# A change to a kernel

A Trainium2 kernel in raw Bass for eight cores. Each change is traced through the code before it is run; then its result is given, and at the end why.

## The inputs

From the reference program:

~~~python
D_MODEL = 1024
BATCH = 2
SEQ = 8192
DEPTH = 1
GRID_W = 64
CTX_LEN = 256
HEAD_DIM = 64
N_Q_HEADS = 8
N_KV_HEADS = 2
GQA_GROUP = N_Q_HEADS // N_KV_HEADS
WINDOW = 128
BLOCK = 128
ROPE_BASE = 10000.0
ROPE_PAIRS = HEAD_DIM // 4
N_GMLP_GROUPS = 8
GMLP_GROUP_DIM = 64
GMLP_WIDTH = N_GMLP_GROUPS * GMLP_GROUP_DIM
CHUNK = 128
FFN_HIDDEN = ((8 * D_MODEL // 3 + 255) // 256) * 256
Q_W = N_Q_HEADS * HEAD_DIM
KV_W = N_KV_HEADS * HEAD_DIM
IN_SPLITS = (Q_W, Q_W + KV_W, Q_W + 2 * KV_W, Q_W + 2 * KV_W + GMLP_WIDTH,
             Q_W + 2 * KV_W + 2 * GMLP_WIDTH, Q_W + 2 * KV_W + 2 * GMLP_WIDTH + D_MODEL)
IN_W = Q_W + 2 * KV_W + 2 * GMLP_WIDTH + 2 * D_MODEL
LN_EPS = 1e-5
NEG_INF = -1e30
DEEPNORM_ALPHA = (2 * DEPTH) ** 0.25
DEEPNORM_BETA = (8 * DEPTH) ** -0.25
kernel_name = 'hybrid_window_gqa_gmlp_dit_block'
def setup_inputs(seed: int = 0) -> dict:
    key = jax.random.key(seed)
    ks = jax.random.split(key, 21)
    f32 = jnp.float32
    def nrm(k, shape, s):
        return jax.random.normal(k, shape, f32) * s
    return {
        'x': nrm(ks[0], (BATCH, SEQ, D_MODEL), 1.0),
        'c': nrm(ks[1], (BATCH, D_MODEL), 1.0),
        'ctx': nrm(ks[2], (BATCH, CTX_LEN, D_MODEL), 1.0),
        'c_ctx': nrm(ks[3], (D_MODEL,), 1.0),
        'w_ada': nrm(ks[4], (DEPTH, D_MODEL, 6 * D_MODEL), 0.5 * D_MODEL ** -0.5),
        'b_ada': nrm(ks[5], (DEPTH, 6 * D_MODEL), 0.02),
        'w_in': nrm(ks[6], (DEPTH, D_MODEL, IN_W), D_MODEL ** -0.5),
        'attn_sink': nrm(ks[7], (DEPTH, N_Q_HEADS), 0.5),
        'gmlp_ln_g': 1.0 + nrm(ks[8], (DEPTH, GMLP_WIDTH), 0.02),
        'gmlp_ln_b': nrm(ks[9], (DEPTH, GMLP_WIDTH), 0.02),
        'w_spatial': nrm(ks[10], (DEPTH, N_GMLP_GROUPS, CHUNK, CHUNK), CHUNK ** -0.5),
        'b_spatial': 1.0 + nrm(ks[11], (DEPTH, N_GMLP_GROUPS, CHUNK), 0.02),
        'w_branch_a': nrm(ks[12], (DEPTH, Q_W, D_MODEL), Q_W ** -0.5),
        'w_branch_b': nrm(ks[13], (DEPTH, GMLP_WIDTH, D_MODEL), GMLP_WIDTH ** -0.5),
        'w_out': nrm(ks[14], (DEPTH, D_MODEL, D_MODEL), DEEPNORM_BETA * D_MODEL ** -0.5),
        'ln1_g': 1.0 + nrm(ks[15], (DEPTH, D_MODEL), 0.02),
        'ln1_b': nrm(ks[16], (DEPTH, D_MODEL), 0.02),
        'w_ffn_in': nrm(ks[17], (DEPTH, D_MODEL, 2 * FFN_HIDDEN), D_MODEL ** -0.5),
        'w_ffn_out': nrm(ks[18], (DEPTH, FFN_HIDDEN, D_MODEL), DEEPNORM_BETA * FFN_HIDDEN ** -0.5),
        'ln2_g': 1.0 + nrm(ks[19], (DEPTH, D_MODEL), 0.02),
        'ln2_b': nrm(ks[20], (DEPTH, D_MODEL), 0.02),
    }
~~~

## The kernel

This version passes the check below. Parts that the changes do not touch are left out, as marked.

~~~python
import numpy as np
from contextlib import ExitStack
import concourse.bass as bass
import concourse.mybir as mybir
from concourse.bass_utils import run_bass_kernel_spmd
F32 = mybir.dt.float32
BF16 = mybir.dt.bfloat16
AF = mybir.ActivationFunctionType
ALU = mybir.AluOpType
NCORES = 8
D = 1024
T = 2048
NT = 16
TH = 2304
NTH = 18
CTX = 256
FFH = 2816
NF = 22
FG = 2
NR = NF // FG
ALPHA = 2.0 ** 0.25
EPS = 1e-5
SEQ = 8192
IN_SPLITS = (512, 640, 768, 1280, 1792, 2816, 3840)
DEBUG_STOP = None
class Sched:
    ENG = ('pe', 'act', 'dve', 'pool', 'sp')
    def __init__(self):
        self.q = {e: [] for e in self.ENG}
        self.cnt = {e: 0 for e in self.ENG}
        self.waited = {e: {} for e in self.ENG}
        self.dmacnt = {}
    def _resolve(self, eng, deps):
        ws = []
        stack = [deps]
# ... lines 36 to 44 left out
        for (p, t) in flat:
            if self.waited[eng].get(p, 0) >= t:
                continue
            self.waited[eng][p] = t
            ws.append((p, t))
        return ws
    def op(self, eng, fn, deps=(), sig=True):
        ws = self._resolve(eng, deps)
        tick = None
        if sig:
            self.cnt[eng] += 1
            tick = (eng, self.cnt[eng])
        self.q[eng].append((ws, fn, eng if sig else None, 1))
        return tick
    def dma(self, eng, fn, key, deps=()):
        ws = self._resolve(eng, deps)
        self.dmacnt[key] = self.dmacnt.get(key, 0) + 16
        self.q[eng].append((ws, fn, 'dma:' + key, 16))
        return ('dma:' + key, self.dmacnt[key])
    def barrier(self):
        ticks = [(e, c) for e, c in self.cnt.items() if c > 0]
        ticks += [('dma:' + k, c) for k, c in self.dmacnt.items()]
        for e in self.ENG:
            ws = self._resolve(e, ticks)
            if ws:
                self.q[e].append((ws, None, None, 0))
    def emit(self, nc, es):
        sems = {}
        for e in self.ENG:
            sems[e] = es.enter_context(nc.semaphore("s_" + e))
        for k in self.dmacnt:
            sems['dma:' + k] = es.enter_context(nc.semaphore("d_" + k))
        block = es.enter_context(nc.Block())
        reg = {'pe': block.tensor, 'act': block.scalar, 'dve': block.vector,
               'pool': block.gpsimd, 'sp': block.sync}
        for e in self.ENG:
            items = self.q[e]
            def body(engine, items=items):
                for (ws, fn, sigkey, inc) in items:
                    for (p, t) in ws:
                        engine.wait_ge(sems[p], t)
                    if fn is None:
                        continue
                    ins = fn(engine)
                    if sigkey is not None:
                        ins.then_inc(sems[sigkey], inc)
            reg[e](body)
class Arena:
    def __init__(self, nc, es, nbytes):
        self.t = es.enter_context(nc.sbuf_tensor("arena", [128, nbytes // 2], BF16))
        self.nbytes = nbytes
        self.top = 0
        self.marks = {}
# ... lines 98 to 115 left out
def run_pipeline(stages, n_items, hook=None):
    K = len(stages)
    for it in range(n_items + K - 1):
        for k in reversed(range(K)):
            i = it - k
            if 0 <= i < n_items:
                stages[k](i)
        if hook is not None:
            hook(it)
def build_nc(debug_stop=None):
    nc = bass.Bass("TRN2", target_bir_lowering=False)
    es = ExitStack()
    S = Sched()
    def din(name, shape):
        return nc.dram_tensor(name, list(shape), F32, kind="ExternalInput").ap()
# ... lines 131 to 157 left out
    out_d = nc.dram_tensor("out", [T, D], F32, kind="ExternalOutput").ap()
    xmid_d = nc.dram_tensor("xmid_d", [T, D], F32).ap()
    dbg = {}
    ARENA_BYTES = 212736
    A = Arena(nc, es, ARENA_BYTES)
    bank = es.enter_context(nc.psum_tensor("bank", [128, 8 * 512], F32))
    def bk(i):
        return bank[:, i * 512:(i + 1) * 512]
    def bk2(i):
        return bank[:, i * 512:(i + 2) * 512]
    def bkb(i):
        return bk(i).bitcast(BF16)
# ... lines 170 to 185 left out
    CONST_END = A.top
    RA = A.top
    hT, _, nbA = A.alloc(BF16, [8, TH])
    RB = A.top
    RB_SIZE = 64 * 1024
    A.top = RB + RB_SIZE
    RC = A.top
    RC_SIZE = 36 * 1024
    A.top = RC + RC_SIZE
    RD = A.top
    RD_SIZE = 32 * 1024
    A.top = RD + RD_SIZE
    RE = A.top
    RE_SIZE = ARENA_BYTES - RE
    assert RE_SIZE >= 24 * 1024, RE_SIZE
    o = RB
    qT, _, nb = A.alloc(BF16, [4, T], at=o); o += nb
    guT, _, nb = A.alloc(BF16, [4, T], at=o); o += nb
    vn, _, nb = A.alloc(BF16, [NT, 512], at=o); o += nb
    RK = o
    kT, _, nb = A.alloc(BF16, [TH], at=o); o += nb
    kcT, _, nb = A.alloc(BF16, [CTX], at=o); o += nb
    vaug, _, nb = A.alloc(BF16, [NTH, 2, 66], at=o); o += nb
    vcaug, _, nb = A.alloc(BF16, [2, 2, 66], at=o); o += nb
    RB_END = o
    assert RK == RB + 48 * 1024 and o <= RB + RB_SIZE, (o - RB)
    yaT, ybT, h2T = qT, guT, hT
    def sp_load(dst, src, key='const', deps=()):
        return S.dma('sp', lambda e, dst=dst, src=src: e.dma_start(out=dst, in_=src), key, deps)
    def pool_cast_load(dst, src, key, deps=()):
        return S.dma('pool', lambda e, dst=dst, src=src: e.dma_start(out=dst, in_=src, max_dma_last_dim=4096), key, deps)
    def flat(ap):
        return ap.rearrange('p a b -> p (a b)')
    def colpos(ti):
        return {0: 2048, NT + 1: 2176}.get(ti, (ti - 1) * 128)
    o = RC
    wqk, _, nb = A.alloc(BF16, [5, 8, 128], at=o); o += nb
    wu, _, nb = A.alloc(BF16, [4, 8, 128], at=o); o += nb
    wvvb, _, nb = A.alloc(BF16, [8, 640], at=o); o += nb
    hcT, _, nb = A.alloc(BF16, [8, CTX], at=o); o += nb
    scb, _, nb = A.alloc(BF16, [8, 128], at=o); o += nb
    wst, _, nb = A.alloc(BF16, [8, 128], at=o); o += nb
    assert o <= RC + RC_SIZE, (o - RC)
    wring0 = [A.alloc(BF16, [8, 512], at=RB + i * 8192)[0] for i in range(4)]
    xin = [A.alloc(F32, [D], at=RD + i * 4096)[0] for i in range(4)]
    ropet = [A.alloc(F32, [2, 512], at=RD + 20 * 1024 + i * 4096)[0] for i in range(2)]
    rt1 = [A.alloc(F32, [512], at=RD + 28 * 1024 + i * 2048)[0] for i in range(2)]
    cvec_f, _, _ = A.alloc(F32, [16], at=RE)
    badac, _, _ = A.alloc(F32, [64], at=RE + 64)
    g1bc, _, nb = A.alloc(F32, [1024], at=RE + 384)
    RE_FREE = RE + 384 + nb
    wring1 = [A.alloc(BF16, [8, 512], at=RE_FREE + i * 8192)[0] for i in range(2)]
    gvb = [A.alloc(F32, [512], at=RE_FREE + 16 * 1024 + i * 2048)[0] for i in range(2)]
    xnh = [A.alloc(BF16, [D], at=at)[0] for at in (
        RD + 16 * 1024, RD + 18 * 1024, RE_FREE + 20 * 1024, RE_FREE + 22 * 1024)]
    rt2 = [A.alloc(F32, [512], at=RB_END + i * 2048)[0] for i in range(2)]
    qraw = [A.alloc(BF16, [512], at=RB_END + 4096)[0], qraw1]
    assert RB_END + 5120 <= RB + RB_SIZE and RE_FREE + 24 * 1024 <= ARENA_BYTES
    groups = [[('x', 1 + 4 * g + i) for i in range(4)] for g in range(4)]
    groups.append([('x', 0), ('x', NT + 1), ('c', 0), ('c', 1)])
    t_cvec = sp_load(cvec_f, cvec, 'cvec')
    t_badac = sp_load(badac, badac_d, 'badac')
    t_ident = pool_cast_load(ident, ident_d, 'ident')
    xin_free = [None] * 4
    t_x = {}
    def x_load(g, i, deps=()):
        kindt, ti = groups[g][i]
        src = xh if kindt == 'x' else ctxb
        t_x[(g, i)] = S.dma('sp', lambda e, i=i, src=src, ti=ti: e.dma_start(out=xin[i], in_=src[ti * 128:(ti + 1) * 128, :]),
                            'xin%d' % i, deps=[xin_free[i], deps])
    for i in range(4):
        x_load(0, i)
    t_wada0 = {}
    for blk in (0, 2, 1, 3):
        t_wada0[blk] = pool_cast_load(flat(wring0[blk]), wada[blk], 'wada_e%d' % blk)
    t_m2 = S.op('pool', lambda e: e.memset(neghalf, -0.5))
    t_m3 = S.op('pool', lambda e: e.memset(epst, EPS))
    t_vones = S.op('pool', lambda e: e.memset(vaug[:, :, :, 64:66], 1.0))
    t_vcones = S.op('pool', lambda e: e.memset(vcaug[:, :, :, 64:66], 1.0))
    rope_free = [None, None]
    t_rope = [None] * 5
    def rope_load(g, deps=()):
        n_ = 512 if g < 4 else 256
        sp_load(ropet[g % 2][:, 0, 0:n_], ropec_d[:, g * 512:g * 512 + n_], 'rope%d' % (g % 2), deps=[rope_free[g % 2], deps])
        t_rope[g] = sp_load(ropet[g % 2][:, 1, 0:n_], ropes_d[:, g * 512:g * 512 + n_], 'rope%d' % (g % 2))
    t_wqk, t_wu = [None] * 5, [None] * 4
    first = [('u', 0), ('u', 1), ('q', 0), ('u', 2), ('q', 1), ('u', 3), ('q', 2), ('q', 3), ('q', 4)]
    for kd, m in first:
        if kd == 'u':
            t_wu[m] = pool_cast_load(flat(wu[:, m]), wu_d[m], 'wu%d' % m)
        else:
            t_wqk[m] = pool_cast_load(flat(wqk[:, m]), wqk_d[m], 'wqk%d' % m)
        if (kd, m) == ('q', 0):
            t_perm = pool_cast_load(perm, perm_d, 'perm')
    t_wvvb = pool_cast_load(flat(wvvb), wvvb_d, 'wvvb')
    T_CONST, t_gb = [t_m2], []
    def cb_load():
        for dst, src in ((flat(wst), wst_d), (glbb, glb_d), (flat(masks), masks_d)):
            T_CONST.append(pool_cast_load(dst, src, 'cb'))
    def sp_consts():
        t_gb.append(sp_load(g1bc, badabc_d[:, 0:1024], 'g1b'))
        t_gb.append(sp_load(g2bc, badabc_d[:, 1024:2048], 'g2b'))
        for dst, src in ((bsbc, bsbc_d), (esink, esink_d), (glgc, glgc_d)):
            T_CONST.append(sp_load(dst, src))
    rope_load(0, t_wada0[3])
    t_sc = S.op('act', lambda e: e.activation(out=sc, in_=cvec_f, func=AF.Silu), deps=[t_cvec])
    t_scb = S.op('pool', lambda e: e.tensor_copy(out=scb, in_=sc[:, 0:8].unsqueeze(2).to_broadcast([128, 8, 128])),
                 deps=[t_sc])
    colkind = {0: 0, 1: 0, 2: 1, 3: 1, 6: 2, 7: 2, 8: 3, 9: 3}
    bcform = {4: (0, 0), 5: (0, 1), 10: (1, 0), 11: (1, 1)}
    t_g = {}
    modc4 = modc.rearrange('p (a b c) -> p a b c', a=4, b=8)
    fb_free = [None] * 8
    def mod_mm(blk, wb_, t_w, pm, t_bank):
        kind = colkind[blk]
        t_l = None
        for s in range(4):
            col = (kind * 8 + (blk % 2) * 4 + s) * 2
            for k in range(8):
                t_l = S.op('pe', lambda e, k=k, s=s, col=col, wb_=wb_, pm=pm: e.matmul(
                    pm[:, col:col + 2], lhsT=wb_[:, k, s * 128:(s + 1) * 128], rhs=sc[:, k:16:8],
                    start=(k == 0), stop=(k == 7)), deps=[t_w, t_sc, t_bank] if k == 0 else (),
                    sig=(k == 7 and s == 3))
        return t_l
    def mod_out(blk, pm, t_mm):
        kind = colkind[blk]
        lo = (kind * 8 + (blk % 2) * 4) * 2
        hi = lo + 8
        t0_ = S.op('dve', lambda e: e.tensor_tensor(out=modc[:, lo:hi], in0=pm[:, lo:hi], in1=badac[:, lo:hi], op=ALU.add),
                   deps=[t_mm, t_badac])
        if kind in (1, 3):
            t0_ = S.op('dve', lambda e: e.tensor_scalar(out=modc[:, lo:hi], in0=modc[:, lo:hi], scalar1=1.0,
                                                        scalar2=None, op0=ALU.add), deps=[t0_])
        return t0_
    def mcol(kind, chunk, which):
        return modc4[:, kind, chunk, which:which + 1]
    dq = {'blocks': [4, 5, 6, 7, 8, 9], 'issued': [], 'n_issued': 0, 'n_done': 0}
    ring1_free = [None, None]
    t_modc23 = []
    def p0_issue():
        if dq['n_issued'] >= len(dq['blocks']):
            return
        blk = dq['blocks'][dq['n_issued']]
        slot = dq['n_issued'] % 2
        dq['n_issued'] += 1
        t_w = pool_cast_load(flat(wring1[slot]), wada[blk], 'wada_d%d' % slot, deps=[ring1_free[slot]])
        dq['issued'].append((blk, slot, t_w))
    def p0_compute(bank):
        blk, slot, t_w = dq['issued'][dq['n_done']]
        dq['n_done'] += 1
        wb_ = wring1[slot]
        pb = bk(bank)
        if blk in colkind:
            ring1_free[slot] = t_mm = mod_mm(blk, wb_, t_w, pb, fb_free[bank])
            t_e = mod_out(blk, pb, t_mm)
            t_modc23.append(t_e)
        else:
            which, half = bcform[blk]
            for k in range(8):
                t_mm = S.op('pe', lambda e, k=k, pb=pb, wb_=wb_: e.matmul(
                    pb, lhsT=scb[:, k, :], rhs=wb_[:, k, :], start=(k == 0), stop=(k == 7)),
                    deps=[t_w, t_scb, fb_free[bank]] if k == 0 else (), sig=(k == 7))
            ring1_free[slot] = t_mm
            dst = (g1bc if which == 0 else g2bc)[:, half * 512:(half + 1) * 512]
            t_e = S.op('dve', lambda e, dst=dst, pb=pb: e.tensor_tensor(out=dst, in0=pb, in1=dst, op=ALU.add),
                       deps=[t_mm, t_gb[which]])
            t_g[(which, half)] = t_e
        fb_free[bank] = t_e
    ln = [dict(ag=[None] * 4, xn=[None] * 4) for _ in groups]
    xnh_free = [None] * 4
    mv_free = [None] * 4
    t_hT = [[None] * 8 for _ in groups]
    def ln_stats(g, i):
        st = stt[:, i]
        mv = mvr[:, i]
        S.op('dve', lambda e: e.bn_stats(out=st[:, 0:6], in_=xin[i][:, 0:512]), deps=[t_x[(g, i)], mv_free[i]], sig=False)
        t1 = S.op('dve', lambda e: e.bn_stats(out=st[:, 6:12], in_=xin[i][:, 512:1024]))
        ln[g]['ag'][i] = S.op('dve', lambda e: e.bn_aggr(out=mv[:, 0:2], in_=st[:, 0:12]), deps=[t1])
    def ln_rstd(g):
        t1 = S.op('pool', lambda e: e.tensor_scalar(out=mvr[:, 0:4, 4:5], in0=mvr[:, 0:4, 1:2], scalar1=EPS, scalar2=None,
                                                    op0=ALU.add), deps=ln[g]['ag'])
        t2 = S.op('pool', lambda e: e.tensor_tensor(out=mvr[:, 0:4, 2:3], in0=mvr[:, 0:4, 4:5],
                                                    in1=neghalf[:, 0:4].unsqueeze(2), op=ALU.pow), deps=[t1, t_m2])
        ln[g]['rs'] = S.op('dve', lambda e: e.scalar_tensor_tensor(
            out=mvr[:, 0:4, 3:4], in0=mvr[:, 0:4, 0:1], scalar=-1.0, in1=mvr[:, 0:4, 2:3], op0=ALU.mult, op1=ALU.mult),
            deps=[t2])
    def ln_norm(g, i):
        mv = mvr[:, i]
        t_n = S.op('act', lambda e, mv=mv: e.activation(out=xnh[i], in_=xin[i], func=AF.Identity, scale=mv[:, 2:3], bias=mv[:, 3:4]),
                   deps=[ln[g]['rs'], xnh_free[i]])
        ln[g]['xn'][i] = t_n
        xin_free[i] = t_n
        mv_free[i] = t_n
        if g + 1 < len(groups):
            x_load(g + 1, i, t_wada0[3])
    def tp_view(bank, half):
        return bkb(bank)[:, half * 512:(half + 1) * 512]
    def ln_turn(g, chunks, banks):
        for i in range(4):
            for n, c in enumerate(chunks):
                t_tr = S.op('pe', lambda e, c=c, i=i, dst=tp_view(banks[n // 2], n % 2)[:, i * 128:(i + 1) * 128]: e.transpose(
                    dst, xnh[i][:, c * 128:(c + 1) * 128], ident),
                    deps=([fb_free[b_] for b_ in banks] + [t_ident] if i == 0 else []) + [ln[g]['xn'][i]] if n == 0 else (),
                    sig=(n == len(chunks) - 1))
            if chunks[-1] == 7:
                xnh_free[i] = t_tr
        ln[g][('tr', chunks[0])] = t_tr
    def ln_out(g, chunks, banks, t_mod):
        t_tr = ln[g][('tr', chunks[0])]
        for n, c in enumerate(chunks):
            src = tp_view(banks[n // 2], n % 2)
            eng = 'dve' if (c // 2) % 2 == 0 else 'act'
            parts = [(hT[:, c, g * 512:(g + 1) * 512], src, 0)] if g < 4 else [
                (hT[:, c, 2048:2304], src[:, 0:256], 0), (hcT[:, c, :], src[:, 256:512], 1)]
            for dst, sr, which in parts:
                if eng == 'act':
                    t_e = S.op('act', lambda e, dst=dst, sr=sr, c=c, which=which: e.activation(
                        out=dst, in_=sr, func=AF.Identity, scale=mcol(1, c, which), bias=mcol(0, c, which)),
                        deps=[t_tr, t_mod[c // 4]])
                else:
                    t_e = S.op('dve', lambda e, dst=dst, sr=sr, c=c, which=which: e.tensor_scalar(
                        out=dst, in0=sr, scalar1=mcol(1, c, which), scalar2=mcol(0, c, which), op0=ALU.mult, op1=ALU.add),
                        deps=[t_tr, t_mod[c // 4]])
            fb_free[banks[n // 2]] = t_hT[g][c] = t_e
    qraw_free = [None, None]
    rt_free = [None, None]
    t_qg = [[] for _ in range(4)]
    t_kg = [None] * 5
    t_gu = [[] for _ in range(4)]
    gvb_free = [None, None]
    t_v = [None] * NTH
    t_vc = [None] * 2
    t_vn = [None] * NT
    cnt = {'qk': 0, 'u': 0}
    qk_open = []
    v_open = []
    def qk_mm(m, g, pairs=((0, 1), (2, 1))):
        i = cnt['qk']; cnt['qk'] += 1
        b0, b1 = pairs[i % 2]
        n_ = 512 if g < 4 else 256
        pq = bk(b0)[:, 0:n_]
        for k in range(8):
            t_mm = S.op('pe', lambda e, k=k, pq=pq, m=m, rhs=hT[:, k, g * 512:g * 512 + n_]: e.matmul(
                pq, lhsT=wqk[:, m, k, :], rhs=rhs, start=(k == 0), stop=(k == 7)),
                deps=[t_wqk[m], fb_free[b0], t_hT[g][k]] if k == 0 else [t_hT[g][k]], sig=(k == 7))
        r = i % 2
        t_raw = S.op('act', lambda e, dst=qraw[r][:, 0:n_], pq=pq: e.activation(out=dst, in_=pq, func=AF.Copy),
                     deps=[t_mm, qraw_free[r]])
        qk_open.append((m, g, n_, b0, b1, r, t_mm, t_raw))
    def qk_rope():
        m, g, n_, b0, b1, r, t_mm, t_raw = qk_open.pop(0)
        pq, ps_ = bk(b0)[:, 0:n_], bk(b1)[:, 0:n_]
        t_pm = S.op('pe', lambda e, ps_=ps_, src=qraw[r][:, 0:n_]: e.matmul(ps_, lhsT=perm, rhs=src, start=True, stop=True),
                    deps=[t_raw, t_perm, fb_free[b1]])
        qraw_free[r] = t_pm
        rp = ropet[g % 2]
        t_1 = S.op('dve', lambda e, dst=rt1[r][:, 0:n_], pq=pq, rp=rp, n_=n_: e.tensor_tensor(
            out=dst, in0=pq, in1=rp[:, 0, 0:n_], op=ALU.mult), deps=[t_mm, t_raw, t_rope[g], rt_free[r]])
        t_2 = S.op('dve', lambda e, dst=rt2[r][:, 0:n_], ps_=ps_, rp=rp, n_=n_: e.tensor_tensor(
            out=dst, in0=ps_, in1=rp[:, 1, 0:n_], op=ALU.mult), deps=[t_pm])
        fb_free[b0] = t_2
        fb_free[b1] = t_2
        rope_free[g % 2] = t_2
        dst = qT[:, m, g * 512:g * 512 + n_] if m < 4 else kT[:, g * 512:g * 512 + n_]
        t_3 = S.op('pool', lambda e, dst=dst, a=rt1[r][:, 0:n_], b=rt2[r][:, 0:n_]: e.tensor_tensor(
            out=dst, in0=a, in1=b, op=ALU.add), deps=[t_1, t_2])
        rt_free[r] = t_3
        if m < 4:
            t_qg[g].append(t_3)
        else:
            t_kg[g] = t_3
        return t_pm
    def u_bank(banks):
        b_ = banks[cnt['u'] % len(banks)]
        cnt['u'] += 1
        return b_
    def u_unit(m, g, banks=(4, 5)):
        b_ = u_bank(banks)
        for k in range(8):
            t_mm = S.op('pe', lambda e, k=k, pq=bk(b_), m=m, g=g: e.matmul(
                pq, lhsT=wu[:, m, k, :], rhs=hT[:, k, g * 512:(g + 1) * 512],
                start=(k == 0), stop=(k == 7)), deps=[t_wu[m], fb_free[b_], t_hT[g][k]] if k == 0 else [t_hT[g][k]], sig=(k == 7))
        fb_free[b_] = t_e = S.op('act', lambda e, pq=bk(b_), m=m, g=g: e.activation(
            out=guT[:, m, g * 512:(g + 1) * 512], in_=pq, func=AF.Gelu_apprx_tanh), deps=[t_mm])
        t_gu[g].append(t_e)
    def v_unit(g, b_, tiles=(0, 1, 2, 3)):
        for i in tiles:
            kindt, ti = groups[g][i]
            lh = hT[:, :, colpos(ti):colpos(ti) + 128] if kindt == 'x' else hcT[:, :, ti * 128:(ti + 1) * 128]
            for k in range(8):
                t_mm = S.op('pe', lambda e, k=k, pv=bk(b_)[:, i * 128:(i + 1) * 128], lh=lh: e.matmul(
                    pv, lhsT=lh[:, k, :], rhs=wvvb[:, k, 0:128], start=(k == 0), stop=(k == 7)),
                    deps=[t_wvvb, fb_free[b_], t_hT[g]] if i == k == 0 else (), sig=(k == 7))
        if tiles[-1] < 3:
            return
        pv = bk(b_).rearrange('p (t a b) -> p t a b', t=4, a=2)
        outs = [(vaug[:, 1 + 4 * g:5 + 4 * g], pv)] if g < 4 else [(vaug[:, 0:NT + 2:NT + 1], pv[:, 0:2]), (vcaug, pv[:, 2:4])]
        for dst, src in outs:
            fb_free[b_] = t_e = S.op('act', lambda e, dst=dst[:, :, :, 0:64], src=src: e.activation(out=dst, in_=src, func=AF.Copy),
                                     deps=[t_mm, t_vones, t_vcones])
        for kindt, ti in groups[g]:
            (t_v if kindt == 'x' else t_vc)[ti] = t_e
        return t_mm
    def vb_unit(g, i, banks=(4, 5)):
        mt = 4 * g + i
        b_ = u_bank(banks)
        for k in range(8):
            t_mm = S.op('pe', lambda e, k=k, pvb=bk(b_), lh=hT[:, k, mt * 128:(mt + 1) * 128]: e.matmul(
                pvb, lhsT=lh, rhs=wvvb[:, k, 128:640], start=(k == 0), stop=(k == 7)),
                deps=[t_wvvb, fb_free[b_], t_hT[g]] if k == 0 else (), sig=(k == 7))
        r = mt % 2
        fb_free[b_] = t_ge = S.op('act', lambda e, g_=gvb[r], pvb=bk(b_): e.activation(out=g_, in_=pvb, func=AF.Gelu_apprx_tanh),
                                  deps=[t_mm, gvb_free[r]])
        v_open.append((mt, t_ge))
    def vn_stats():
        mt, t_ge = v_open[0]
        r = mt % 2
        st = stt[:, 4 + r]; mv = mvr[:, 4 + r]
        t1 = S.op('dve', lambda e: e.bn_stats(out=st[:, 0:6], in_=gvb[r]), deps=[t_ge, st_free[4 + r]])
        t2 = S.op('dve', lambda e: e.bn_aggr(out=mv[:, 0:2], in_=st[:, 0:6]), deps=[t1])
        t3 = S.op('pool', lambda e: e.tensor_scalar(out=mv[:, 4:5], in0=mv[:, 1:2], scalar1=EPS, scalar2=None,
                                                    op0=ALU.add), deps=[t2])
        v_open[0] = (mt, S.op('pool', lambda e: e.tensor_tensor(out=mv[:, 2:3], in0=mv[:, 4:5], in1=neghalf[:, 0:1],
                                                                op=ALU.pow), deps=[t3, t_m2]))
    def vn_norm():
        mt, t_rs = v_open.pop(0)
        r = mt % 2
        mv = mvr[:, 4 + r]
        t_n = S.op('dve', lambda e: e.tensor_scalar(out=vn[:, mt, :], in0=gvb[r], scalar1=mv[:, 0:1], scalar2=mv[:, 2:3],
                                                    op0=ALU.subtract, op1=ALU.mult), deps=[t_rs])
        gvb_free[r] = t_n
        st_free[4 + r] = t_n
        t_vn[mt] = t_n
    for i in range(4):
        ln_stats(0, i)
    ln_rstd(0)
    for i in range(4):
        ln_norm(0, i)
    rope_load(1, t_wvvb)
    ln_turn(0, list(range(8)), [4, 5, 6, 7])
    t_mod = [[], []]
    for blk in (0, 2, 1, 3):
        pm_ = bk(blk)
        t_l = mod_mm(blk, wring0[blk], t_wada0[blk], pm_, None)
        t_e = mod_out(blk, pm_, t_l)
        fb_free[blk] = t_e
        t_mod[blk % 2].append(t_e)
    ln_out(0, list(range(8)), [4, 5, 6, 7], t_mod)
    PAIRS = [((0, 1), (3,)), ((2, 3), (6,)), ((4, 5), (7,)), ((6, 7), (3,))]
    def group_seq(g):
        s = []
        if g == 0:
            for n, (kd, m) in enumerate(first):
                s += [(u_unit, m, g)] if kd == 'u' else [(qk_mm, m, g)]
                if n and first[n - 1][0] == 'q':
                    s += [(qk_rope,)]
            s += [(vb_unit, g, 0), (qk_rope,), (vb_unit, g, 1), (vb_unit, g, 2), (vb_unit, g, 3)]
        else:
            for m in range(4):
                s += [(qk_mm, m, g), (u_unit, m, g), (qk_rope,), (vb_unit, g, m)]
            s += [(qk_mm, 4, g)]
        return s
    def do(seq, side):
        n = 0
        for fn, *args in seq:
            fn(*args)
            if fn is qk_rope:
                continue
            if fn is vb_unit:
                if len(v_open) > 1:
                    vn_norm()
                vn_stats()
            elif v_open:
                vn_norm()
            for sfn, *sargs in side.get(n, []):
                sfn(*sargs)
            n += 1
    s0 = {5: [(ln_stats, 1, 0)], 6: [(ln_stats, 1, 1)], 7: [(ln_stats, 1, 2)], 8: [(ln_stats, 1, 3), (ln_rstd, 1)],
          9: [(ln_norm, 1, 0), (ln_norm, 1, 1)], 10: [(ln_norm, 1, 2), (ln_norm, 1, 3)],
          11: [(ln_turn, 1, (0, 1, 2, 3), (6, 7)), (ln_turn, 1, (4, 5, 6, 7), (2, 3))],
          12: [(ln_out, 1, (0, 1, 2, 3), (6, 7), t_mod), (ln_out, 1, (4, 5, 6, 7), (2, 3), t_mod), (p0_issue,)]}
    def side_of(g, at, last):
        side = {}
        def put(n, *work):
            side.setdefault(min(n, last), []).extend(work)
        for i in range(4):
            if g < 4:
                put(at + i, (ln_stats, g, i))
                put(at + 4 + i, (ln_norm, g, i))
            else:
                put(at + i, (ln_norm, g, i))
            n = at + (8 if g < 4 else 4) + i
            if i:
                put(n, (ln_out, g) + PAIRS[i - 1] + (t_mod,))
            put(n, (ln_turn, g) + PAIRS[i])
        if g < 4:
            side[at + 3].append((ln_rstd, g))
        put(n + 1, (ln_out, g) + PAIRS[3] + (t_mod,))
        return side
    def bs_sum():
        for g in range(8):
            t_b2 = S.op('pe', lambda e, g=g: e.matmul(
                bk(7)[(g % 2) * 64:(g % 2 + 1) * 64, (g // 2) * 128:(g // 2 + 1) * 128],
                lhsT=glbb[:, g * 64:(g + 1) * 64], rhs=wst[:, g, :], start=True, stop=True),
                deps=[T_CONST, fb_free[7]] if g == 0 else (), sig=(g == 7))
        fb_free[7] = S.op('dve', lambda e: e.tensor_tensor(out=bsbc, in0=bk(7), in1=bsbc, op=ALU.add), deps=[t_b2, T_CONST])
        T_CONST.append(fb_free[7])
    def add(side, n, *work):
        side.setdefault(n, []).extend(work)
    s1 = side_of(2, 1, 12)
    add(s1, 1, (sp_consts,))
    add(s1, 2, (p0_issue,))
    add(s1, 3, (cb_load,))
    add(s1, 8, (p0_compute, 6))
    add(s1, 12, (p0_issue,))
    s2 = side_of(3, 0, 12)
    add(s2, 1, (p0_compute, 7), (p0_issue,))
    add(s2, 3, (bs_sum,))
    add(s2, 6, (p0_compute, 6))
    for i in range(4):
        add(s2, min(10 + i, 12), (ln_stats, 4, i))
    add(s2, 12, (ln_rstd, 4), (p0_issue,))
    do(group_seq(0), s0)
    v_unit(0, u_bank((4, 5)))
# ... lines 610 to 621 left out
    for k in range(8):
        t_mm = S.op('pe', lambda e, k=k, pq=bk(b_)[:, 0:CTX]: e.matmul(pq, lhsT=wqk[:, 4, k, :], rhs=hcT[:, k, :],
                                                                     start=(k == 0), stop=(k == 7)),
                    deps=[fb_free[b_], t_hT[4]] if k == 0 else (), sig=(k == 7))
    fb_free[b_] = t_kc = S.op('act', lambda e, pq=bk(b_)[:, 0:CTX]: e.activation(out=kcT, in_=pq, func=AF.Copy), deps=[t_mm])
    vn_norm()
    v_unit(4, u_bank((4, 5)))
# ... lines 629 to 633 left out
    def rstd_part(slot, deps):
        mv = mvr[:, slot]
        t4 = S.op('dve', lambda e: e.reciprocal(out=mv[:, 2:3], in_=mv[:, 4:5]), deps=[deps])
        t5 = S.op('dve', lambda e: e.scalar_tensor_tensor(out=mv[:, 3:4], in0=mv[:, 0:1], scalar=-1.0, in1=mv[:, 2:3],
                                                          op0=ALU.mult, op1=ALU.mult), deps=[t4])
        return mv[:, 0:1], mv[:, 2:3], mv[:, 3:4], t5
    NPT = 10
    PT = [A.alloc(BF16, [8, 128], at=RD + i * 2048)[0] for i in range(NPT)]
# ... lines 642 to 649 left out
    dens, _, _ = A.alloc(F32, [2, 16], at=RB_END + 4096)
    t_esk = S.op('act', lambda e: e.activation(out=esink, in_=esink, func=AF.Exp), deps=[T_CONST])
    esk = esink
    ws_free = [None, None]
    wo = {'t': None}
    def wout_step(n):
        r, k, hs = n % 2, n // 2, slice((n % 2) * 512, (n % 2 + 1) * 512)
        if n < 2:
            ws_free[r] = t_pend
        t_l = S.dma('sp', lambda e, dst=wstage[r], n=n: e.dma_start(out=dst, in_=wout_d[:, n * 512:(n + 1) * 512]),
                    'wos%d' % r, deps=[ws_free[r]])
        wo['t'] = S.op('pool', lambda e, k=k, hs=hs, src=wstage[r]: e.tensor_tensor(
            out=woutb[:, k, hs], in0=src, in1=g1bc[:, hs], op=ALU.mult), deps=[t_l, t_g1, ring1_free])
        ws_free[r] = wo['t']
# ... lines 664 to 666 left out
    def gmlp_tile(t):
        b0 = 6 + t % 2
        pf = bk(b0)
        for c in range(4):
            for gi in range(2):
                g = 2 * c + gi
                outp = pf[gi * 64:(gi + 1) * 64, c * 128:(c + 1) * 128]
                t_mm = S.op('pe', lambda e, outp=outp, g=g, t=t: e.matmul(
                    outp, lhsT=vn[:, t, g * 64:(g + 1) * 64], rhs=wst[:, g, :], start=True, stop=True),
                    deps=[fb_free[b0], t_vn[t]] if (c == 0 and gi == 0) else (), sig=(c == 3 and gi == 1))
        gm[t] = t_mm
# ... lines 678 to 685 left out
        fb_free[b0] = t_sb
# ... lines 687 to 696 left out
    def att_srcs(j):
        srcs = []
        for s in range(3):
            kt = j + s
            kg = 4 if kt in (0, NT + 1) else (kt - 1) // 4
            srcs.append((kT[:, colpos(kt):colpos(kt) + 128], vaug[:, kt], t_v[kt], t_kg[kg]))
        for s in range(2):
            srcs.append((kcT[:, s * 128:(s + 1) * 128], vcaug[:, s], t_vc[s], t_kc))
        return srcs
    def att_scores(j, s):
# ... lines 707 to 716 left out
        for kv in range(2):
            t_mm = S.op('pe', lambda e, psb=bk(2 * i2 + kv), ksrc=ksrc, kv=kv, j=j, first=not masked: e.matmul(
                psb, lhsT=ksrc[kv * 64:(kv + 1) * 64, :], rhs=qT[kv * 64:(kv + 1) * 64, :, j * 128:(j + 1) * 128],
                start=first, stop=True), deps=[s_free[i2], t_k, t_qg[j // 4]] if kv == 0 else (), sig=(kv == 1))
        t_e = S.op('act', lambda e, pt=PT[slot], psb=bk2(2 * i2): e.activation(
            out=pt.rearrange('p a b -> p (a b)'), in_=psb, func=AF.Exp, scale=0.125),
            deps=[t_mm, pt_free[slot]])
        s_free[i2] = t_e
        if s == 0:
            t_e = S.op('dve', lambda e, pt=PT[slot], mi=int(j > 0): e.tensor_tensor(
                out=pt, in0=pt, in1=masks[:, mi:mi + 1, :].to_broadcast([128, 8, 128]), op=ALU.mult), deps=[t_e, T_CONST])
        att[j]['p'][s] = t_e
    def att_pv(j, kv, gs):
        base = (j % 2) * 5
# ... lines 731 to 770 left out
        fb_free[b0] = t_ya[j]
# ... lines 772 to 780 left out
    def wc1_load(n):
        m, h = n // 2, n % 2
        dst, src = ((flat(wab[m]), wc1_d[m][:, 0:1024]), (flat(wg[m]), wc1_d[m][:, 1024:3072]))[h]
        t_wc1[m][h] = pool_cast_load(dst, src, 'wc1_%d' % m, [t_pend])
# ... lines 785 to 821 left out
    NWK = 5
# ... lines 823 to 825 left out
    NWR = 3
    w1 = [A.alloc(BF16, [8, 512], at=RC + i * 8192)[0] for i in range(NWR)]
    sgb = [A.alloc(F32, [512], at=RC + 24 * 1024 + i * 2048)[0] for i in range(2)]
    act_at = [RB + f * 4096 for f in range(16)] + [RD + f * 4096 for f in range(6)]
    act = [A.alloc(BF16, [T], at=at)[0] for at in act_at]
    w2_at = [RC + 28 * 1024, RC + 32 * 1024, RD + 24 * 1024, RD + 28 * 1024] + [RE + 384 + i * 4096 for i in (1, 2, 3, 4, 5, 6, 0)]
    w2 = [A.alloc(BF16, [FG, 1024], at=at)[0] for at in w2_at]
    t_ln1 = [sp_load(ln1b, ln1b_d.rearrange('p (a b) -> p a b', a=2), 'ln1', [t_att, t_wout]), sp_load(ln1g, ln1g_d, 'ln1', [t_wout])][-1]
    fb_free = [s_free[0], s_free[0], s_free[1], s_free[1], o_free[0], o_free[1], fb_free[6], fb_free[7]]
# ... lines 835 to 843 left out
    def c1_pe(tg, m):
        tok = slice(tg * 512, (tg + 1) * 512)
        d = c1[(tg, m)] = {}
        for name, bank, w, lo, n, src, dep in (
                ('ga', 0, wg[m], 0, 8, hT, [t_wc1[m]]), ('gb', 1, wg[m], 8, 8, hT, []),
                ('a', 2, wab[m], 0, 4, yaT, t_ya[4 * tg:4 * tg + 4]), ('b', 3, wab[m], 4, 4, ybT, t_yb[4 * tg:4 * tg + 4])):
            for k in range(n):
                t_mm = S.op('pe', lambda e, k=k, n=n, p=bk(bank), lhs=w[:, lo + k, :], rhs=src[:, k, tok]: e.matmul(
                    p, lhsT=lhs, rhs=rhs, start=(k == 0), stop=(k == n - 1)),
                    deps=[dep, fb_free[bank]] if k == 0 else (), sig=(k == n - 1))
            d[name] = t_mm
    def c1_act(tg, m):
        d = c1[(tg, m)]
        r = 2 * (m % 2)
        for i, name in enumerate(('ga', 'gb')):
            fb_free[i] = d['s' + name] = S.op('act', lambda e, dst=sga[r + i], p=bk(i): e.activation(
                out=dst, in_=p, func=AF.Sigmoid), deps=[d[name], sga_free[r + i]])
    def c1_out(tg, m):
        d = c1[(tg, m)]
        r = 2 * (m % 2)
        for i, (name, sig) in enumerate((('a', 'sga'), ('b', 'sgb'))):
            fb_free[2 + i] = t_p = S.op('dve', lambda e, dst=sga[r + i], p=bk(2 + i): e.tensor_tensor(
                out=dst, in0=p, in1=dst, op=ALU.mult), deps=[d[name], d[sig]])
        t_merged[(m, tg)] = S.op('pool', lambda e, dst=merged[tg % 2][:, m, :], a=sga[r], b=sga[r + 1]: e.tensor_tensor(
            out=dst, in0=a, in1=b, op=ALU.add), deps=[t_p, merged_free[tg % 2]])
        sga_free[r] = sga_free[r + 1] = t_merged[(m, tg)]
    def c2_x(t):
        c2[t]['x'] = S.dma('sp', lambda e, dst=wk[t % NWK], t=t: e.dma_start(out=dst, in_=xh[(t + 1) * 128:(t + 2) * 128, :]),
                           'wk%d' % (t % NWK), deps=[wk_free[t % NWK]])
    def c2_mm(t):
        tg = t // 4
        for half in range(2):
            for k in range(8):
                t_mm = S.op('pe', lambda e, k=k, p=bk(4 + half), lhs=merged[tg % 2][:, k, (t % 4) * 128:(t % 4 + 1) * 128],
                            rhs=woutb[:, k, half * 512:(half + 1) * 512]: e.matmul(
                    p, lhsT=lhs, rhs=rhs, start=(k == 0), stop=(k == 7)),
                    deps=[t_wout, fb_free[4 + half], [t_merged[(kk, tg)] for kk in range(8)]] if k == 0 else (), sig=(k == 7))
            c2[t][('mm', half)] = t_mm
        if t % 4 == 3:
            merged_free[tg % 2] = t_mm
    def c2_stats(t, slot, deps):
        w = wk[t % NWK]
        st = stt[:, slot]
        mv = mvr[:, slot]
        S.op('dve', lambda e: e.bn_stats(out=st[:, 0:6], in_=w[:, 0:512]), deps=[deps, st_free[slot]], sig=False)
        t1 = S.op('dve', lambda e: e.bn_stats(out=st[:, 6:12], in_=w[:, 512:1024]))
        t2 = S.op('dve', lambda e: e.bn_aggr(out=mv[:, 0:2], in_=st[:, 0:12]), deps=[t1])
        t3 = S.op('pool', lambda e: e.tensor_scalar(out=mv[:, 4:5], in0=mv[:, 1:2], scalar1=EPS, scalar2=None, op0=ALU.add),
                  deps=[t2])
        return S.op('pool', lambda e: e.tensor_tensor(out=mv[:, 2:3], in0=mv[:, 4:5], in1=neghalf[:, 0:1], op=ALU.pow),
                    deps=[t3, t_m2])
    def c2_evac(t):
        w = wk[t % NWK]
        for half in range(2):
            hs = slice(half * 512, (half + 1) * 512)
            fb_free[4 + half] = t_e = S.op('dve', lambda e, p=bk(4 + half), w=w[:, hs]: e.scalar_tensor_tensor(
                out=w, in0=w, scalar=ALPHA, in1=p, op0=ALU.mult, op1=ALU.add),
                deps=[c2[t][('mm', half)], c2[t]['x']])
        c2[t]['rs1'] = c2_stats(t, t % 4, [t_e])
    def c2_norm(t, slot, key, dst, deps):
        w = wk[t % NWK]
        mv = mvr[:, slot]
        t1 = S.op('dve', lambda e: e.scalar_tensor_tensor(
            out=mv[:, 3:4], in0=mv[:, 0:1], scalar=-1.0, in1=mv[:, 2:3], op0=ALU.mult, op1=ALU.mult), deps=[c2[t][key]])
        st_free[slot] = t2 = S.op('act', lambda e, w=w, dst=dst: e.activation(
            out=dst, in_=w, func=AF.Identity, scale=mv[:, 2:3], bias=mv[:, 3:4]), deps=[t1, deps])
        return t2
    def c2_norm1(t):
        w = wk[t % NWK]
        t_n = c2_norm(t, t % 4, 'rs1', w, ())
        c2[t]['g'] = S.op('pool', lambda e: e.tensor_tensor(out=w, in0=w, in1=ln1g, op=ALU.mult), deps=[t_n, t_ln1])
    def c2_xmid(t):
        w = wk[t % NWK]
        t_b = S.op('dve', lambda e: e.tensor_tensor(
            out=w.rearrange('p (a b) -> p a b', a=2), in0=w.rearrange('p (a b) -> p a b', a=2), in1=ln1b, op=ALU.add), deps=[c2[t]['g'], t_ln1])
        t_spill[t] = S.dma('sp', lambda e, t=t: e.dma_start(out=xmid_d[t * 128:(t + 1) * 128, :], in_=w),
                           'spill%d' % (t % NWK), deps=[t_b])
        c2[t]['rs2'] = c2_stats(t, 4 + t % 4, [t_b])
    def c2_norm2(t):
        c2[t]['n2'] = c2_norm(t, 4 + t % 4, 'rs2', xnb[t % 4], xnb_free[t % 4])
        wk_free[t % NWK] = [c2[t]['n2'], t_spill[t]]
    def c2_turn(t):
        c2[t]['tr'] = xnb_free[t % 4] = S.dma('sp', lambda e, src=xnb[t % 4], t=t: e.dma_start_transpose(
            out=h2T[:, :, t * 128:(t + 1) * 128], in_=src), 'turn%d' % (t % 4), deps=[c2[t]['n2']])
    def c2_out(g):
        for c in range(8):
            h = h2T[:, c, g * 512:(g + 1) * 512]
            deps = [[c2[4 * g + i]['tr'] for i in range(4)], t_modc]
            if c % 2 == 0:
                t_h2[g].append(S.op('dve', lambda e, h=h, c=c: e.tensor_scalar(
                    out=h, in0=h, scalar1=mcol(3, c, 0), scalar2=mcol(2, c, 0), op0=ALU.mult, op1=ALU.add), deps=deps))
            else:
                t_h2[g].append(S.op('act', lambda e, h=h, c=c: e.activation(
                    out=h, in_=h, func=AF.Identity, scale=mcol(3, c, 0), bias=mcol(2, c, 0)), deps=deps))
    w_free = [None] * NWR
# ... lines 939 to 943 left out
    def load_w1(r):
        slot = r % NWR
        t_w1[r] = pool_cast_load(flat(w1[slot]), wff1_d[r], 'wf1_%d' % slot, deps=[w_free[slot]])
    def load_w2(r, deps=()):
        t_w2[r] = pool_cast_load(flat(w2[r]), wff2_d[r], 'wf2_%d' % r, deps)
# ... lines 949 to 963 left out
    def gu_out(u):
        f, tg, b0, s_, t_p = u
        tok = slice(tg * 512, (tg + 1) * 512)
        fb_free[b0] = t_s = S.op('act', lambda e, dst=sgb[s_], p=bk(b0): e.activation(out=dst, in_=p, func=AF.Silu),
                                 deps=[t_p[0], sg_free[s_]])
        fb_free[b0 + 1] = sg_free[s_] = t_act[(f, tg)] = S.op('dve', lambda e, f=f, p=bk(b0 + 1), sg=sgb[s_]: e.tensor_tensor(
            out=act[f][:, tok], in0=p, in1=sg, op=ALU.mult), deps=[t_p[1], t_s, t_spill[NT - NWK:] if f >= 16 else None])
    wg2 = [A.alloc(BF16, [8, 512], at=RD + i * 8192)[0] for i in range(2)]
    scb2, _, _ = A.alloc(BF16, [8, 128], at=RD + 16 * 1024)
    t_g2 = []
    def g2_unit():
        b0 = gu['pairs'][gu['i'] % len(gu['pairs'])]
        gu['i'] += 1
        for half in range(2):
            for k in range(8):
                t_mm = S.op('pe', lambda e, k=k, p=bk(b0 + half), half=half: e.matmul(
                    p, lhsT=scb2[:, k, :], rhs=wg2[half][:, k, :], start=(k == 0), stop=(k == 7)),
                    deps=[t_wg2, t_scb2, fb_free[b0 + half]] if k == 0 else (), sig=(k == 7))
            fb_free[b0 + half] = t_e = S.op('dve', lambda e, dst=g2bc[:, half * 512:(half + 1) * 512], p=bk(b0 + half): e.tensor_tensor(
                out=dst, in0=p, in1=dst, op=ALU.add), deps=[t_mm, t_gb[1]])
            t_g2.append(t_e)
    steps = {}
    def at(slot, fn, *args):
        steps.setdefault(slot, []).append((fn, args))
    def run(slot):
        for fn, args in steps.pop(slot, []):
            fn(*args)
# ... lines 991 to 1048 left out
    NXM, NY = 3, 3
# ... lines 1050 to 1066 left out
    def xm_load(t):
        r3 = t % NXM
        tl[t]['x'] = S.dma('sp', lambda e, t=t, r3=r3: e.dma_start(out=xm[r3], in_=xmid_d[t * 128:(t + 1) * 128, :]),
                           'xm%d' % r3, deps=[t_gu_end, t_spill[t], xm_free[r3]])
    def dn_pieces(t):
        n = 2 if t < NT - 1 else 4
        return [((t % 4 * 2 + i) % 8, slice(i * D // n, (i + 1) * D // n)) for i in range(n)]
    def dn_mm(t):
        tl[t]['mm'] = []
        for b_, cs in dn_pieces(t):
            for f in range(NF):
                t_mm = S.op('pe', lambda e, pd=bk(b_)[:, 0:cs.stop - cs.start], f=f, t=t, cs=cs: e.matmul(
                    pd, lhsT=act[f][:, t * 128:(t + 1) * 128], rhs=w2[f // FG][:, f % FG, cs],
                    start=(f == 0), stop=(f == NF - 1)),
                    deps=([fb_free[b_]] if f == 0 else []) + [t_w2[f // FG], t_act[(f, t // 4)]], sig=(f == NF - 1))
            tl[t]['mm'].append(t_mm)
    def dn_evac(t):
# ... lines 1084 to 1096 left out
        tl[t]['ag'] = S.op('dve', lambda e, mv=mv, st=st, n=len(pieces): e.bn_aggr(out=mv[:, 0:2], in_=st[:, 0:6 * n]), deps=[t_c])
        tl[t]['sq'] = S.op('act', lambda e, mv=mv: e.activation(out=mv[:, 4:5], in_=mv[:, 1:2], func=AF.Sqrt,
                                                                bias=epst[:, 0:1], scale=1.0), deps=[tl[t]['ag']])
    def dn_norm(t):
# ... lines 1101 to 1126 left out
def finish(nc, es, S, dbg, final_ticks):
    dbg_ticks = []
    for name, spec in dbg.items():
        ap, shape = spec[0], spec[1]
        dt_ = spec[2] if len(spec) > 2 else F32
        d = nc.dram_tensor("dbg_" + name, list(shape), dt_, kind="ExternalOutput").ap()
        dbg_ticks.append(S.dma('sp', lambda e, d=d, ap=ap: e.dma_start(out=d, in_=ap), 'dbg', deps=final_ticks))
    S.barrier()
    S.emit(nc, es)
    es.close()
    return nc
def _rope_tables(start):
# ... lines 1139 to 1142 left out
    C = np.zeros((64, TH), np.float64)
# ... lines 1144 to 1151 left out
    C = C.astype(np.float32)
    Sg = Sg.astype(np.float32)
    return np.concatenate([C, C], 0), np.concatenate([Sg, Sg], 0)
def _perm_matrix():
    P = np.zeros((128, 128), np.float32)
    for m in range(128):
        d = m % 64
        dd = d % 32
        partner = d + 16 if dd < 16 else d - 16
        P[(m // 64) * 64 + partner, m] = 1.0
    return P
# ... lines 1163 to 1172 left out
    def ktile(w):
        n = w.shape[1]
        return np.ascontiguousarray(w.reshape(8, 128, n).transpose(1, 0, 2)).reshape(128, 8 * n)
# ... lines 1176 to 1180 left out
    def mtile(w):
        m = w.shape[1] // 128
        return np.ascontiguousarray(w.reshape(8, 128, m, 128).transpose(2, 1, 0, 3)).reshape(m, 128, 1024)
# ... lines 1184 to 1235 left out
    for core in range(NCORES):
# ... lines 1237 to 1249 left out
        m.update(xh=xhalo, ctxb=np.ascontiguousarray(ctx[b]), cvec=cv, ropec=rc, ropes=rs, masks=np.ascontiguousarray(mk))
        in_maps.append(m)
    return in_maps
_NC_CACHE = {}
def kernel(**inputs):
    in_maps = prep_inputs(inputs)
    if 'nc' not in _NC_CACHE:
        _NC_CACHE['nc'] = build_nc(None)
    nc = _NC_CACHE['nc']
    res = run_bass_kernel_spmd(nc, in_maps, core_ids=list(range(NCORES)))
    out = np.zeros((2, SEQ, D), np.float32)
    for core in range(NCORES):
        b = core // 4
        seg = core % 4
        out[b, seg * T:(seg + 1) * T] = res.results[core]["out"]
    return out
~~~

## The check

Each version is built for the chip and then run in the instruction-level simulator with its race detector on. The run must end, and the outputs must be finite and agree with the reference within bounds. A version can fail by a data race, a semaphore race, a deadlock, NaN or inf, wrong values, a read of memory that it has not written, or a refusal by the build. The simulator fills memory that was never written with NaN and refuses most reads of bytes that still belong to an earlier tile. The race detector takes semaphore waits and drains, with what follows from them, as order. Queue order serves between TensorE's matmuls and transposes, except in the row-tile case below; on another engine it does not order a compute instruction's write after an earlier compute instruction's read, whatever the distance. It also counts as data races, when nothing orders them, two engines on one PSUM bank and 32-partition quadrant, reads included; two matmuls from different row tiles of one tiling mode into one bank and quadrant; and two Pool instructions in which different Q7 cores both read or both write the same 16 partitions, the cores being counted from each operand's start partition. A wait on an engine's compute instruction covers its earlier compute instructions. Most reads of SBUF or PSUM bytes last written under another tensor's name are refused, padding included.

## Change 1, to the kernel above

~~~diff
--- before.py
+++ after.py
@@ -394,7 +394,7 @@
         t_tr = ln[g][('tr', chunks[0])]
         for n, c in enumerate(chunks):
             src = tp_view(banks[n // 2], n % 2)
-            eng = 'dve' if (c // 2) % 2 == 0 else 'act'
+            eng = 'act' if c % 2 == 0 else 'dve'
             parts = [(hT[:, c, g * 512:(g + 1) * 512], src, 0)] if g < 4 else [
                 (hT[:, c, 2048:2304], src[:, 0:256], 0), (hcT[:, c, :], src[:, 256:512], 1)]
             for dst, sr, which in parts:
@@ -406,7 +406,8 @@
                     t_e = S.op('dve', lambda e, dst=dst, sr=sr, c=c, which=which: e.tensor_scalar(
                         out=dst, in0=sr, scalar1=mcol(1, c, which), scalar2=mcol(0, c, which), op0=ALU.mult, op1=ALU.add),
                         deps=[t_tr, t_mod[c // 4]])
-            fb_free[banks[n // 2]] = t_hT[g][c] = t_e
+            t_hT[g][c] = t_e
+            fb_free[banks[n // 2]] = [t_hT[g][c - 1], t_e] if n % 2 else t_e
     qraw_free = [None, None]
     rt_free = [None, None]
     t_qg = [[] for _ in range(4)]
~~~

### Trace

1. The diff, hunk by hunk.
- Hunk 1, `ln_out`: the engine choice changes from `'dve' if (c // 2) % 2 == 0 else 'act'` to `'act' if c % 2 == 0 else 'dve'`. It touches the PSUM reads through `tp_view(banks[n // 2], n % 2)`, the writes of `hT` and `hcT`, and the ticks on `s_act` and `s_dve`.
- Hunk 2, `ln_out`: `t_hT[g][c] = t_e` is kept. `fb_free[banks[n // 2]]` becomes `[t_hT[g][c - 1], t_e]` for odd `n` and `t_e` for even `n`.

2. Layout of the sources. `tp_view(bank, half)` returns `bkb(bank)[:, half * 512:(half + 1) * 512]`. `bk(i)` is 512 fp32 columns, 2048 bytes per partition. As bf16 it has 1024 columns, so half 0 is bytes 0 to 1023 and half 1 is bytes 1024 to 2047 of the same bank, on all 128 partitions.

3. First call, `ln_out(0, list(range(8)), [4, 5, 6, 7], t_mod)`, where n = c.
- c=0: bank 4, half 0; before dve, now act.
- c=1: bank 4, half 1; before dve, now dve.
- c=2: bank 5, half 0; before act, now act.
- c=3: bank 5, half 1; before act, now dve.
- c=4, 5: bank 6; before dve and dve, now act and dve.
- c=6, 7: bank 7; before act and act, now act and dve.
Before the change each bank had one reading engine. Now each has two.

4. Is the act read of bank 4 (c=0) ordered against the dve read (c=1)? Both branches carry `deps=[t_tr, t_mod[c // 4]]`. `t_tr = ln[g][('tr', chunks[0])]` is the pe tick of the last transpose. `t_mod[0]` holds the `mod_out` ticks of blk 0 and 2, both dve. Neither list holds the other chunk's tick. `t_hT[g][c - 1]` is stored in `fb_free` only and is not passed to the `S.op` for c.

5. Could an earlier wait supply the order indirectly? For act first, dve would need a wait that covers the c=0 tick on `s_act`, directly or through another engine's wait. Every instruction traced before `ln_out` has lower act ticks: `t_sc` and the four `ln_norm` activations. `t_tr` follows those through `ln[g]['xn'][i]`, and nothing later. The c=0 tick has no waiter until `u_unit` or `qk_mm`, which come after. For dve first, act would need a wait on the c=1 dve tick, but its highest dve wait is the blk 2 tick of `mod_out`, issued earlier. Lines 36 to 44 of `_resolve` are left out; the printed part emits waits only for entries of `flat`, and the dependency lists passed in hold no such tick. The two reads are unordered in both directions.

6. Does it matter that the columns are disjoint and both accesses are reads? The check counts two engines on one PSUM bank and 32-partition quadrant as a data race, reads included. The Trainium skill, "PSUM — Partial Sum Buffer", states that a ScalarE read with a VectorE read on one bank and quadrant raises the collision error, also at disjoint columns, and that colliding readers mostly get wrong data. Both reads span partitions 0 to 127, so all four quadrants of bank 4 are shared. This is a data race, repeated on banks 5, 6 and 7.

7. Later calls. In `s0`, chunks (0, 1, 2, 3) on banks (6, 7) put act and dve on bank 6 (c=0, 1) and bank 7 (c=2, 3); chunks (4, 5, 6, 7) on (2, 3) do likewise. `PAIRS` gives (0, 1) on bank 3, (2, 3) on 6, (4, 5) on 7, (6, 7) on 3, each an act and dve pair. For g=4 each chunk has two parts, so two act reads and two dve reads share the bank. The same fault recurs in every group.

8. Hunk 2: is the bank released too early to the next writer? Every chunk list starts on an even c and has even length, so odd n means odd c, and `t_hT[g][c - 1]` was set on the trip before. After c=1, `fb_free[4]` is [act tick c=0, dve tick c=1]. For g=4, `t_e` is the last part's tick, and a wait on it covers the engine's earlier part. The next writer therefore waits on both readers. Nested lists already reach `_resolve` as `t_mod[c // 4]`, so the new value has a form it receives. This closes write-after-read only; it orders nothing between the readers.

9. Readers of `hT`. `qk_mm` and `u_unit` wait on `t_hT[g][k]` for each k; `v_unit` and `vb_unit` wait on the whole `t_hT[g]`. Each entry is the tick of the engine that now writes chunk k, so these reads stay covered.

10. Legality and values. ScalarE and VectorE both read bf16 from PSUM at aligned starts, with one PSUM input each. `Identity` with `scale=mcol(1, ...)`, `bias=mcol(0, ...)` and `tensor_scalar` with mult then add compute the same affine map. No allocation changes, and no wait points at a later tick, so no deadlock is added.

11. Weighing. The build should accept the kernel and the arithmetic is unchanged. The one fault is the unordered ScalarE and VectorE reads of one bank, lacking order on every schedule. The forecast is a data race, first met in `ln_out` for group 0 on bank 4, chunks 0 and 1.

Verdict before the run: it fails with a data race (chance of passing: 4 in 100).

### Result

The version failed with a data race.

~~~text
PsumBankConflict: PSUM bank conflict (core 0): DVE READ(bank) and the earlier Activation READ(bank) both use PSUM bank 4, partitions 0-31, and nothing orders them: the earlier instruction is Activation instruction #6 and engine DVE is only synchronized with Activation instructions through #5.
Prior Instruction I-5983 : ACT Activation out=[dt.bfloat16@arena_set+5568:[[106368, 128], [1, 512]]] in=[dt.bfloat16@bank_set+4096:[[8192, 128], [1, 512]], dt.float32@arena_set+400:[[53184, 128], [1, 1]], dt.float32@arena_set+416:[[53184, 128], [1, 1]], 0] func=ActivationFunctionType.Identity  update:S[s_act]++1
Current Instruction I-6992 : DVE TensorScalarPtr out=[dt.bfloat16@arena_set+7872:[[106368, 128], [1, 512]]] in=[dt.bfloat16@bank_set+4608:[[8192, 128], [1, 512]], dt.float32@arena_set+418:[[53184, 128], [1, 1]], dt.float32@arena_set+402:[[53184, 128], [1, 1]]] op0=AluOpType.mult reverse0=False op1=AluOpType.add reverse1=False apply_transpose=False is_tensor_scalar_addr=False is_scalar_tensor_tensor=False is_tensor_tensor_scan=False negate_second_output=False  update:S[s_dve]++1
~~~

## Trying a fix

Steps 4 to 6 found this fault. The message's bank 4, partitions 0-31, pairs Activation #6, chunk 0, with the DVE read of chunk 1, synchronized only through #5. A repair must pass chunk `c - 1`'s tick to the DVE read; `ln_out` serves every group, so one line covers all banks.

~~~diff
--- before.py
+++ after.py
@@ -406,5 +406,5 @@
                     t_e = S.op('dve', lambda e, dst=dst, sr=sr, c=c, which=which: e.tensor_scalar(
                         out=dst, in0=sr, scalar1=mcol(1, c, which), scalar2=mcol(0, c, which), op0=ALU.mult, op1=ALU.add),
-                        deps=[t_tr, t_mod[c // 4]])
+                        deps=[t_tr, t_mod[c // 4], t_hT[g][c - 1]])
             t_hT[g][c] = t_e
             fb_free[banks[n // 2]] = [t_hT[g][c - 1], t_e] if n % 2 else t_e
~~~

The `dve` branch runs only for odd `c`, whose even neighbour shares the bank and was issued on `act` just before. Its tick covers both parts when `g` is 4. The added wait points backward in trace order, so it closes no cycle, and `fb_free` still holds both readers for the next writer. No space changes. The remaining risk is an order that left-out lines drew from the old engine split; it looks small. Chance of passing: 93 in 100.

The patched version passed the check.

The pass confirms that the added wait on `t_hT[g][c - 1]` is accepted in every group and closes no cycle; the patched version was not run on a chip. It cures the fault and keeps the split by parity of `c`. The try's "must" is too strong: any other wait that orders the two reads of a bank, or one reading engine for each bank as in the original, would also remove the race. It gives up the overlap of the two reads of one bank. The list in `fb_free` is now more than needed, since the odd read already follows the even one; no run tested it alone.

## Why change 1 failed

The rule is in the check and in the Trainium skill, "PSUM — Partial Sum Buffer": two engines that access one bank and 32-partition quadrant with nothing to order them can collide, read against read and at disjoint columns included. In the original kernel the same `deps` lines were safe because `(c // 2) % 2` gave each bank one reading engine.

A chip would be harmed whenever the two reads overlap: that page reports error status 1004 and mostly wrong data for colliding readers.

The trace in hindsight. Steps 3 to 6 decided it and hold. Steps 5 and 8 rested partly on left-out lines of `_resolve`. The message settles step 5's doubt whether a hidden wait orders the pair, and the build accepted step 8's nested list. The repeats on banks 5 to 7 (step 6) and in later groups (step 7) are not shown by the failing run, which reports one conflict; they follow from the code, and the patched version orders them all through the same line. The trace named no second fault, and the pass shows none.

To carry over. When a change redistributes PSUM evacuation between ScalarE and VectorE, map each read to its bank and quadrant, and check that every bank and quadrant has one reading engine or an order between the reads of the two, from a wait or from what follows from one. A release list that makes the next writer wait on both readers does not order the readers against each other.
